# A change to a kernel

A Trainium2 kernel in raw Bass. Each change is traced through the code before it is run; then its result is given, and at the end why.

## The inputs

From the reference program:

~~~python
D_MODEL = 1024
BATCH = 1
SEQ = 512
DEPTH = 1
EPS = 1e-6
D_FF = 4 * D_MODEL
M_HEADS = 4
M_DV = D_MODEL // 8
M_DQK = M_DV // 2
M_CONV = 5
M_CHUNK = 128
A_HEADS = 4
A_NOPE = D_MODEL // 8
A_ROPE = D_MODEL // 16
A_DV = D_MODEL // 8
A_DH = A_NOPE + A_ROPE
Q_LORA = D_MODEL // 4
KV_LORA = D_MODEL // 8
ROPE_THETA = 10000.0
Q_BLOCK = 128
M_QK_W = M_HEADS * M_DQK
M_V_W = M_HEADS * M_DV
N_GATES = 4 * M_HEADS
D_MIX = M_HEADS * M_DV + A_HEADS * A_DV
IN_WIDTHS = (M_QK_W, M_QK_W, M_V_W, M_V_W, N_GATES, Q_LORA, KV_LORA, A_ROPE)
D_IN = M_QK_W * 2 + M_V_W * 2 + N_GATES + Q_LORA + KV_LORA + A_ROPE
MIX_WIDTH = D_MODEL
RET_HEADS = 4
RET_DK = MIX_WIDTH // (2 * RET_HEADS)
RET_DV = MIX_WIDTH // (2 * RET_HEADS)
RET_WIDTH = RET_HEADS * RET_DV
RET_CHUNK = 128
DIFF_HEADS = 4
DIFF_DQK = MIX_WIDTH // (4 * DIFF_HEADS)
DIFF_DV = 2 * DIFF_DQK
DIFF_WIDTH = DIFF_HEADS * DIFF_DV
IN_COLS = sum(IN_SPLITS)
IN_OFFSETS = [int(o) for o in np.cumsum(IN_SPLITS)[:-1]]
def setup_inputs(seed=0):
    out = dict(first_inputs(seed))
    for name, value in second_inputs(seed + 1).items():
        if name != "x":
            out[name + "_2"] = value
    return out
def setup_inputs(seed=0):
    import zlib
    import numpy as np
    out = dict(_drawn_inputs(seed))
    spreads = {}
    factors = {'g_mix_norm': 3.108,
     'conv_b': 23.535,
     'g_mlstm_out': 4.918,
     'g_cq': 8.0,
     'g_ckv': 8.0,
     'g_q': 8.0,
     'g_k': 8.0,
     'norm_mix_g_2': 3.096,
     'diff_subln_g_2': 34.26,
     'norm_ffn_g_2': 22.719,
     'final_norm_g_2': 7.124,
     'g_ffn_norm': 3.625}
    for name, (base, spread) in spreads.items():
        noise = np.random.default_rng([zlib.crc32(name.encode()), seed]).standard_normal(out[name].shape)
        drawn = base * np.exp(spread * noise) if base else spread * noise
        out[name] = __import__('jax').numpy.asarray(drawn.astype(out[name].dtype))
    for name, factor in factors.items():
        out[name] = (out[name] * factor).astype(out[name].dtype)
    return out
~~~

## The kernel

This version passes the check below. Parts that the changes do not touch are left out, as marked.

~~~python
from contextlib import ExitStack
import numpy as np
import concourse.bass as bass
from concourse import mybir
F32 = mybir.dt.float32
BF16 = mybir.dt.bfloat16
U32 = mybir.dt.uint32
I32 = mybir.dt.int32
ALU = mybir.AluOpType
ACT = mybir.ActivationFunctionType
AX = mybir.AxisListType
P = 128
T = 512
NT = T // P
D = 1024
KD = D // P
EPS = 1e-6
H = 4
DQK = 64
DV = 128
NC = T // P
TAPS = 5
A_NOPE, A_ROPE = 128, 64
A_DH = A_NOPE + A_ROPE
Q_LORA, KV_LORA = 256, 128
N_GATES = 16
D_FF = 4096
TAIL = N_GATES + Q_LORA + KV_LORA + A_ROPE
C_CQ, C_CKV, C_KPE = N_GATES, N_GATES + Q_LORA, N_GATES + Q_LORA + KV_LORA
ROWS = 36
RET_DK = 128
DIFF_D = 64
P_HEADS = 8
# ... lines 34 to 37 left out
CW = 512
FF_GROUPS = D_FF // CW
EX_GROUPS = N_KEYS // 4
RING = 4
# ... lines 42 to 60 left out
    at, cols = 0, []
# ... lines 62 to 78 left out
    def did(self, instruction):
        instruction.then_inc(self.sem, 1)
        self.n += 1
    def wait(self):
        self.eng.wait_ge(self.sem, self.n)
def build(nc, ins, out):
    ctx = ExitStack()
    with ctx:
        def sbuf(name, shape, dt=F32):
            return ctx.enter_context(nc.sbuf_tensor(name, shape, dt))
        def sem(name):
            return ctx.enter_context(nc.semaphore(name))
        x_sb = sbuf("x_sb", [P, NT, D])
        consts = sbuf("consts", [P, TABLE.shape[1]])
        ring = sbuf("ring", [P, RING, 4096])
        split = sbuf("split", [P, 2, 2, 4096], BF16)
        arena = sbuf("arena", [P, 20480])
        gains = sbuf("gains", [P, 64])
        small = sbuf("small", [P, 624])
        bcast = sbuf("bcast", [P, 1024])
        u_split = sbuf("u_split", [P, 2, 4096], BF16)
        ps = ctx.enter_context(nc.psum_tensor("ps", [P, 8, 512], F32))
# ... lines 101 to 104 left out
        ident = const("ident")
        iota = const("iota")
        mask = [const("mask_fw"), const("mask_bw")]
        def bank(i):
            return ps[:, i, :]
        def part(base, at, *shape, dt=F32):
            n = 1
            for s in shape:
                n *= s
            words = n if dt is not BF16 else n // 2
            a = base[:, at:at + words]
            if dt is not F32:
                a = a.bitcast(dt)
            if len(shape) > 1:
                names = "abcd"[:len(shape)]
                a = a.rearrange("p (%s) -> p %s" % (" ".join(names), " ".join(names)),
                                **dict(zip(names, shape)))
            return a
# ... lines 123 to 129 left out
        sumsq = small[:, 0:32]
        mean_eps = small[:, 32:64]
        rstd = small[:, 64:96]
        minus_half = small[:, 96:128]
        prev_max = small[:, 128:132]
        dec_rows = small[:, 132:136]
        dec_cols = small[:, 136:168].rearrange("p (a b) -> p a b", a=8)
        den = small[:, 168:176].rearrange("p (a b) -> p a b", a=2)
        den_t = small[:, 176:184].rearrange("p (a b) -> p a b", a=2)
        den_r = small[:, 184:192].rearrange("p (a b) -> p a b", a=2)
        row_max = small[:, 192:224]
        row_nmax = small[:, 224:256]
        row_sum = small[:, 256:288]
# ... lines 143 to 162 stand in the diff
        gate_cols = part(split_words, 5632, 4, NC, ROWS)
        conv_rows = part(split_words, 6208, T)
        state = part(split_words, 6720, 2, 3, 132)
        k_dec = part(split_words, 7512, 2, 3, DQK)
        conv_w = part(split_words, 7896, 4, 8)
        ones = part(split_words, 7936, P)
        qk_sumsq = small[:, 512:544].rearrange("p (t h) -> p t h", t=NT)
# ... lines 170 to 180 stand in the diff
        turns = part(u_room, 128, NT, A_ROPE // 2)
        angle_c = part(u_room, 256, NT, A_ROPE // 2)
# ... lines 183 to 189 stand in the diff
        xT_lo = part(arena, 6144, KD, T, dt=BF16)
        xn = part(arena, 0, NT, D)
        relu = part(arena, 8192, 2, T)
        hid = part(arena, 9216, 2, T)
# ... lines 194 to 197 left out
        rv = part(arena, 12288, NT, H * DV)
        rg = part(arena, 14336, NT, H * DV)
        dqT = part(arena, 16384, H, T)
        dkT = part(arena, 0, H, T)
        dv2 = part(arena, 2048, NT, H, DV)
        y2 = part(u_room, 0, NT, D)
# ... lines 204 to 267 left out
        sums_6 = [bcast[:, 0:512], bcast[:, 512:1024]]
        sums_7 = [small[:, 112:624], arena[:, 15872:16384]]
        split_flat = split[:, :, :, :].rearrange("p s h n -> p (s h n)")
        out_gain = part(arena, 0, D)
# ... lines 272 to 277 stand in the diff
        ring_in = [sem(f"ring_in{i}") for i in range(RING)]
        filled = sem("filled")
        own_v, own_a, own_p = sem("own_v"), sem("own_a"), sem("own_p")
        ssq_done, rstd_done = sem("ssq_done"), sem("rstd_done")
        xn_done, turned, turned_hi, turned_lo = sem("xn_done"), sem("turned"), sem("turned_hi"), sem("turned_lo")
        mm_done, mm_out = sem("mm_done"), sem("mm_out")
# ... lines 284 to 287 left out
        rows_ready, rows_exp, cols_turned, cols_done = sem("rows_ready"), sem("rows_exp"), sem("cols_turned"), sem("cols_done")
        scores_done, decay_in, decay_exp, probs_done = sem("scores_done"), sem("decay_in"), sem("decay_exp"), sem("probs_done")
        kdec_done, kv_done, state_done = sem("kdec_done"), sem("kv_done"), sem("state_done")
        num_done, num_out, inter_done, head_out = sem("num_done"), sem("num_out"), sem("inter_done"), sem("head_out")
# ... lines 292 to 303 left out
        dif_scores, dif_max, dif_exp, dif_probs, dif_turned, dif_out, dif_pv, dif_y = (
            sem(f"dif_{n}") for n in ("scores", "max", "exp", "probs", "turned", "out", "pv", "y"))
# ... lines 306 to 331 left out
        Z_ORDER = (3, 0, 1, 2)
# ... lines 333 to 375 left out
        def v_block(slot, e, c):
            return ring[:, slot, :].rearrange("p (b e d) -> p e b d", b=2, e=2)[:, e, :, c * 512:(c + 1) * 512]
# ... lines 378 to 380 left out
            at = 8192 + c * 4096 + h * 2048
            return split_flat[:, at:at + 2048].rearrange("p (j d) -> p j d", j=4)
        def pair_banks(p):
# ... lines 384 to 390 stand in the diff
            if stage == "out":
                return (0, 1, 4, 5)[k % 4]
            return ((0, 1, 6, 7, 4, 5, 0, 1) if stage == "mix2" else (0, 1, 4, 5, 6, 7, 0, 1))[k]
        def gate_banks(k):
            return ps[:, 2 * (k % 2):2 * (k % 2) + 2, :].rearrange("p b (t n) -> p (b t) n", t=4)
# ... lines 396 to 398 left out
        def _(sp):
            for t in range(NT):
                sp.dma_start(x_sb[:, t, :], ins["x"][0, t * P:(t + 1) * P, :]).then_inc(x_in[t], 16)
            sp.wait_ge(filled, 4)
            sp.dma_start(gains[:, G_MIX:G_MIX + KD], ins["g_mix_norm"][0].rearrange("(p k) -> p k", k=KD)).then_inc(mix_in, 16)
            sp.dma_start(ident, ins["table"][:, 0:P]).then_inc(mix_in, 16)
            sp.dma_start(pos_rows[0:NT, :].bitcast(I32), ins["positions"][0].rearrange("(t p) -> t p", p=P)).then_inc(mix_in, 16)
            w_in = ins["w_in"][0].rearrange("(p k) n -> p k n", k=KD)
            for p, c in enumerate(Z_ORDER):
                n = z_width(c)
                sp.dma_start(ring_chunk(p, n), w_in[:, :, c * CW:c * CW + n]).then_inc(ring_in[p], 16)
                if p == 0:
                    sp.dma_start(consts[:, P:], ins["table"][:, P:]).then_inc(const_in, 16)
                    sp.dma_start(conv_rows[0:TAPS, :], ins["conv_w"][0]).then_inc(small_in, 16)
                    sp.dma_start(conv_rows[TAPS:TAPS + 1, :], ins["conv_b"]).then_inc(small_in, 16)
                    sp.dma_start(gate_bias, ins["b_gates"].to_broadcast([P, 16])).then_inc(small_in, 16)
# ... lines 415 to 429 left out
                    sp.dma_start(rope_gain[:, 0, :], ins["g_q"][0:1, P:A_DH].to_broadcast([P, A_ROPE])).then_inc(small_in, 16)
                    sp.dma_start(rope_gain[:, 1, :], ins["g_k"][0:1, P:A_DH].to_broadcast([P, A_ROPE])).then_inc(small_in, 16)
                    sp.dma_start(lam_in, ins["diff_lambda_2"].to_broadcast([P, 4, DIFF_D])).then_inc(small_in, 16)
            sp.wait_ge(mm_done, 4)
            sp.dma_start(ring[:, 0, 0:1536].rearrange("p (k n) -> p k n", k=2),
                         ins["w_uq"][0].rearrange("(p k) n -> p k n", k=2)).then_inc(ring_in[0], 16)
            sp.dma_start(ring[:, 0, 1536:2560], ins["w_ukv"][0]).then_inc(ring_in[0], 16)
            w_out = ins["w_out"][0].rearrange("(p k) n -> p k n", k=KD)
            def load_out(c):
                sp.dma_start(ring_chunk(5 + c), w_out[:, :, c * CW:(c + 1) * CW]).then_inc(ring_in[1 + c], 16)
            w_ff1 = ins["w_ff1"][0].rearrange("(p k) n -> p k n", k=KD)
            w_ff2 = ins["w_ff2"][0].rearrange("(g p j) n -> g p (j n)", p=P, j=4)
            def load_ff1(g, slot):
# ... lines 443 to 454 stand in the diff
            peer_v = ins["peer_v_2"][0].rearrange("(p j) d -> p (j d)", p=P)
            def pre_load(n):
                if n >= 2:
                    sp.wait_ge(pre_lo, n - 1)
                sp.dma_start(pre_rows[:, n % 2, :], peer_u[:, n * D:(n + 1) * D]).then_inc(pre_in[n % 2], 16)
# ... lines 460 to 466 left out
            def pre_store(n):
                b = n % 2
                sp.wait_ge(pre_across[b], 32 * (n // 2) + 32)
                sp.dma_start(turned_dram[n // 4, :, n % 4 * 2 * D:(n % 4 + 1) * 2 * D],
# ... lines 471 to 503 left out
            def load_rows(table, g, slot):
                sp.dma_start(ring[:, slot, :], table[:, bass.ds(g * (4 * D), 4 * D)]).then_inc(ring_in[slot], 16)
# ... lines 506 to 509 left out
            def load_turned(g):
                for b in range(2):
                    sp.wait_ge(pre_stored[b], 32 * (g + 1))
                sp.dma_start(ring[:, g % RING, :].bitcast(BF16), turned_dram[g, :, :]).then_inc(ring_in[g % RING], 16)
# ... lines 514 to 525 left out
            def turn_rows(half):
                for h in range(2):
                    sp.dma_start_transpose(turned_u[:, h, 2 * half:2 * half + 2, :, :].rearrange("p j k e -> p (j k) e"),
                                           u_split[:, h, half * 2 * D:(half + 1) * 2 * D]).then_inc(u_across[half], 16)
# ... lines 530 to 602 left out
            sp.dma_start(out_gain, ins["final_norm_g_2"].unsqueeze(0).to_broadcast([P, D])).then_inc(out_gain_in, 16)
            for t in range(NT):
                sp.wait_ge(out_ready, t + 1)
                sp.dma_start(out[0, t * P:(t + 1) * P, :], out_rows[:, t, :]).then_inc(out_stored, 16)
            sp.wait_ge(out_stored, 16 * NT)
        @block.gpsimd
        def _(pool):
# ... lines 610 to 616 stand in the diff
            pool.memset(dec_rows, 0.0).then_inc(filled, 1)
            pool.memset(conv_in[:, :, 0:2], 0.0).then_inc(filled, 1)
            pool.memset(conv_in[:, :, T + 2:T + 4], 0.0).then_inc(filled, 1)
            def inverse_rms(n, width, ssq_count, at=0):
# ... lines 621 to 625 left out
            pool.wait_ge(filled, 9)
            for t in range(NT):
                inverse_rms(1, D, t + 1, t)
            pool.wait_ge(ssq_done, 3 * NT)
            own.did(pool.tensor_scalar(mean_eps[:, 16:20], sumsq[:, 16:20], 1.0 / Q_LORA, EPS, ALU.mult, ALU.add))
# ... lines 631 to 634 left out
            for t in range(NT):
                if t >= 2:
                    pool.wait_ge(qk_turned, t - 1)
                pool.tensor_copy(qk_tok[:, t % 2, H:2 * H, A_NOPE:A_DH],
                                 tail[:, t, C_KPE:TAIL].unsqueeze(1).to_broadcast([P, H, A_ROPE])).then_inc(pe_put, 1)
# ... lines 640 to 654 left out
            def split_low(s, s4):
                pool.wait_ge(w_hi, s + 1)
                pool.tensor_tensor(split[:, s4 % 2, 1, :], ring[:, (s4 + 5) % RING, :], split[:, s4 % 2, 0, :], ALU.subtract).then_inc(w_lo, 1)
# ... lines 658 to 691 left out
            def decayed_queries(h):
                if h >= 2:
                    pool.wait_ge(ret_o, h - 1)
                pool.tensor_tensor(ret_q[:, h % 2, :, :], rqT[:, h, :].rearrange("p (c i) -> p c i", c=NC),
                                   const("cross", h=H, i=P)[:, h, :].unsqueeze(1).to_broadcast([P, NC, P]), ALU.mult).then_inc(ret_qx, 1)
            for s in (22, 23, 24):
                split_low_quarters(s)
            pool.wait_ge(mm_out, MM["in2"] + 16)
# ... lines 700 to 732 left out
            def sums(t):
# ... lines 734 to 740 left out
                pool.tensor_tensor(sums_[:, :, 72:80], first[:, :, 8:16], second[:, :, 0:1].to_broadcast([P, P_HEADS, 8]), ALU.add).then_inc(cands, 1)
# ... lines 742 to 800 left out
            for q in range(4):
                cols = slice(q * 1024, (q + 1) * 1024)
                low_done = pool.tensor_tensor(u_split[:, 1, cols], ring[:, 1, cols], u_split[:, 0, cols], ALU.subtract)
            low_done.then_inc(w_lo, 1)
            for t in range(NT):
                inverse_rms(1, D, 73 + t, t)
        @block.scalar
        def _(act):
            own = Steps(act, own_a)
            squares = Steps(act, ssq_done)
            def sum_squares(src, spare, column):
                if squares.n:
                    squares.wait()
# ... lines 814 to 820 stand in the diff
                act.activation(hT[:, k, :], bank(first_bank(k)), ACT.Copy, scale=gains[:, G_MIX + k:G_MIX + k + 1]).then_inc(turned_hi, 1)
            act.wait_ge(angles, 2)
            act.activation(sin_t, angle, ACT.Sin).then_inc(rotary, 1)
            act.activation(cos_t, angle_c, ACT.Sin).then_inc(rotary, 1)
            act.wait_ge(mm_out, 4)
            for t in range(NT):
                sum_squares(tail[:, t, C_CQ:C_CKV], latent_sq, 16 + t)
            for t in range(NT):
# ... lines 829 to 835 stand in the diff
            def row_exp(i):
                r = (inter_row, em_row, w_row)[i]
                act.wait_ge(rows_ready, 2 + i)
                act.activation(r[0:ROWS, :], r[0:ROWS, :], ACT.Exp).then_inc(rows_exp, 1)
            def values_out(t):
                act.wait_ge(qk_put, t + 1)
                for b in range(2):
                    act.activation(v2[:, t, 2 * b:2 * b + 2, :], bank(4 + b).rearrange("p (h n) -> p h n", h=2)[:, :, A_NOPE:],
                                   ACT.Copy).then_inc(v_put, 1)
# ... lines 845 to 859 left out
            act.activation(t_row[0:ROWS, :], t_row[0:ROWS, :], ACT.Ln, bias=1.0).then_inc(f_log, 1)
            z_out(5)
            z_out(6)
            for i, b in enumerate((0, 1, 4)):
                act.wait_ge(turned, TURN["latent"] + i + 1)
                dst, gain = (cqT[:, i, :], G_CQ + i) if i < 2 else (ckvT, G_CKV)
                act.activation(dst, bank(b), ACT.Copy, scale=gains[:, gain:gain + 1]).then_inc(turned_hi, 1)
# ... lines 867 to 869 left out
            for t in range(NT):
# ... lines 871 to 873 left out
                if t == 1:
                    for f in range(2):
                        act.wait_ge(ktok_turned, f + 1)
                        act.activation(k_tok[:, :, f * P:(f + 1) * P], bank(6 + f).rearrange("p (t c) -> p t c", t=NT), ACT.Copy).then_inc(ktok_done, 1)
# ... lines 878 to 884 left out
            act.wait_ge(mm_out, 16)
            act.activation(o1, o1, ACT.Sigmoid).then_inc(o_sig, 1)
# ... lines 887 to 892 left out
            def out_high(c):
                act.wait_ge(ring_in[1 + c], arrived(1 + c, 1))
                act.activation(split[:, c, 0, :], ring[:, 1 + c, :], ACT.Copy).then_inc(w_hi, 1)
            for h in range(H):
                act.wait_ge(decay_in, h + 1)
                act.activation(decay, decay, ACT.Exp).then_inc(decay_exp, 1)
                attend_exp(4 * h)
                attend_exp(4 * h + 1)
                act.wait_ge(num_done, h + 1)
# ... lines 902 to 908 stand in the diff
                act.wait_ge(head_out, h + 1)
                for t in range(NT):
                    if h == H - 1 and t == 2:
                        attend_exp(4 * h + 3)
                    sum_squares(y1[:, t, h * DV:(h + 1) * DV], u_row[:, 0:P], h * NT + t)
# ... lines 914 to 931 left out
            def split_high(s, s4, rounds):
# ... lines 933 to 936 left out
                act.activation(split[:, s4 % 2, 0, :], ring[:, j4, :], ACT.Copy).then_inc(w_hi, 1)
            def turned_high(stage, gain, hi=xT_hi):
                for k in range(KD):
                    act.wait_ge(turned, TURN[stage] + k + 1)
                    act.activation(hi[:, k, :], bank(turn_bank(stage, k)), ACT.Copy, scale=gains[:, gain + k:gain + k + 1]).then_inc(turned_hi, 1)
            turned_high("out", G_Y1)
            split_high(2, 2, 1)
            for t in range(NT):
                act.wait_ge(mm_out, MM["out"] + NT + t + 1)
# ... lines 946 to 951 left out
            def pre_high(n2, b):
# ... lines 953 to 955 left out
                act.activation(pre_split[:, b, 0, :], pre_rows[:, b, :], ACT.Copy).then_inc(pre_hi, 1)
# ... lines 957 to 1000 left out
            def in2_out(n):
                act.wait_ge(mm_done, MM["in2"] + n + 1)
                act.activation(in2_place(*divmod(n, 4)), bank(2 + n % 2), ACT.Silu if n >= 24 else ACT.Copy).then_inc(mm_out, 1)
# ... lines 1004 to 1007 left out
            for i in range(H * NT):
# ... lines 1009 to 1013 left out
                if i == 0:
                    act.wait_ge(mm_out, MM["in2"] + 12)
# ... lines 1016 to 1026 left out
            def decayed_keys(i):
# ... lines 1028 to 1030 left out
                act.activation(ret_k[:, i % 2, :, :], bank(1).rearrange("p (c d) -> p c d", c=NC), ACT.Copy, scale=kdec[:, i:i + 1]).then_inc(ret_kd, 1)
# ... lines 1032 to 1035 left out
            def y2_high(n):
                k = Y2_BLOCKS[n]
                act.wait_ge(turned, TURN["out2"] + n + 1)
                act.activation(y2T[0][k], bank(Y2_BANKS[n]), ACT.Copy, scale=gains[:, G_Y2 + k:G_Y2 + k + 1]).then_inc(turned_hi, 1)
            def keys_across(b):
                act.wait_ge(keys_turned, b + 1)
                act.activation(keysT[:, 4 * b:4 * b + 4, :], bank(4 + b % 2).rearrange("p (g n) -> p g n", g=4), ACT.Copy).then_inc(keys_out, 1)
# ... lines 1043 to 1069 left out
            for t in range(NT):
                act.wait_ge(mm_out, MM["wq"] - NT + t + 1)
# ... lines 1072 to 1076 left out
            for n in range(16):
# ... lines 1078 to 1082 left out
                act.activation(half_q[:, n % 2, :], bank(2 + n % 2), ACT.Copy).then_inc(mm_out, 1)
# ... lines 1084 to 1114 left out
            def half_highs(i):
                slot, rounds = v_place(2 * i)
                act.wait_ge(ring_in[slot], arrived(slot, rounds))
                for c in range(2):
                    if i >= 1:
                        product_summed(act, 2 * i - 1, 5 + c)
                    src = ring[:, slot, :].rearrange("p (j d) -> p j d", j=4)[:, :, c * 512:(c + 1) * 512]
# ... lines 1122 to 1247 left out
            for j in range(4):
# ... lines 1249 to 1251 left out
                act.activation(last_hi[:, j, :], up_bank(j), ACT.Copy).then_inc(whole_hi_done, 1)
# ... lines 1253 to 1256 left out
            act.activation(u_split[:, 0, :], ring[:, slot, :], ACT.Copy).then_inc(w_hi, 1)
# ... lines 1258 to 1261 left out
        def _(pe):
# ... lines 1263 to 1276 left out
            def z_steps(n, first, last):
# ... lines 1278 to 1282 left out
                if n >= 2:
                    pe.wait_ge(mm_out, n - 1)
# ... lines 1285 to 1323 left out
            pe.transpose(bank(6)[:, 0:NT], pos_f[0:NT, :], ident[0:NT, 0:NT]).then_inc(pos_turned, 1)
# ... lines 1325 to 1347 left out
            for t in range(NT):
# ... lines 1349 to 1356 left out
                if t == 3:
# ... lines 1358 to 1366 left out
                    pe.wait_ge(rows_ready, 5)
                    for d in range(2):
                        for h in range(H):
                            r = 32 * d + h
                            mm = pe.matmul(bank(7)[:, 256 + (d * H + h) * NC:256 + (d * H + h + 1) * NC], ident[0:ROWS, r:r + 1].to_broadcast([ROWS, P]),
                                           dec_rows[0:ROWS, :], start=True, stop=True)
# ... lines 1373 to 1378 left out
                    project(t + 1)
            z_steps(15, 6, KD)
            def mlstm_scores(h):
                at = (h % 2) * DQK
# ... lines 1383 to 1405 stand in the diff
                pe.wait_ge(state_done, h + 1)
# ... lines 1407 to 1418 stand in the diff
                        mm = pe.matmul(bank(2 + d)[:, i * 129:(i + 1) * 129], qkT[at:at + DQK, h // 2, c * P:(c + 1) * P],
                                       state[at:at + DQK, d, i, 0:129], start=True, stop=True)
                mm.then_inc(inter_done, 1)
            def attend_score(i):
# ... lines 1423 to 1425 left out
                at = slice(h % 2 * A_ROPE, (h % 2 + 1) * A_ROPE)
# ... lines 1427 to 1429 left out
            def attend_turn(n):
# ... lines 1431 to 1433 left out
                for i in range(NT):
                    mm = pe.transpose(bank(6)[:, i * P:(i + 1) * P], att[:, n % 2, i * P:(i + 1) * P], ident)
# ... lines 1436 to 1500 left out
            def linear_chunk(s, done_before, feature_rows, hi=xT_hi, lo=xT_lo, turning=None, late=None, turned_next=False):
# ... lines 1502 to 1504 left out
                for r in range(4):
                    n = done_before + r
                    pe.wait_ge(mm_out, n - 1)
# ... lines 1508 to 1562 left out
            def in2_matmuls(first, last):
                for m in range(first, last):
                    n, step = divmod(m, 24)
                    c, r = divmod(n, 4)
                    s = S_IN2 + 3 + c
                    if step == 0:
# ... lines 1569 to 1571 left out
                        pe.wait_ge(mm_out, MM["in2"] + 11 + n)
# ... lines 1573 to 1605 left out
            pe.wait_ge(mm_out, MM["in2"] + 12)
# ... lines 1607 to 1628 left out
            def ret_value(h):
# ... lines 1630 to 1634 left out
                for c in range(NC):
                    dst = bank(5)[:, c * P:(c + 1) * P]
# ... lines 1637 to 1776 left out
            def gate_step(n):
# ... lines 1778 to 1780 left out
                for t in range(HB):
                    h, a, b = HB * n // HT % HOTS, (HB * n % HT + t) // 2, t % 2
                    dst = gate_banks(n)[:, t, :]
# ... lines 1784 to 1859 left out
        def _(dve):
# ... lines 1861 to 1896 left out
            dve.wait_ge(mm_out, 4)
            dve.wait_ge(small_in, 16 * SMALLS)
            for d in range(2):
                for kind in range(2):
                    at = (2 * d + kind) * H
                    dve.tensor_tensor(gate_pad[:, :, kind, 32 * d:32 * d + H], tail[:, :, at:at + H],
                                      gate_bias[:, at:at + H].unsqueeze(1).to_broadcast([P, NT, H]), ALU.add).then_inc(gates_padded, 1)
            dve.wait_ge(conv_turned, 1)
            own.did(dve.tensor_copy(conv_w[:, :, 0:6], bank(4)[:, 0:32].rearrange("p (f t) -> p f t", f=4)[:, :, 0:6]))
            R = slice(0, ROWS)
            DIR = (slice(0, H), slice(32, 32 + H))
            dve.wait_ge(rstd_done, 5)
            for t in range(NT):
                dve.tensor_scalar(tail[:, t, C_CQ:C_CKV], tail[:, t, C_CQ:C_CKV], rstd[:, 16 + t:17 + t], None, ALU.mult).then_inc(latent_done, 1)
                dve.tensor_scalar(tail[:, t, C_CKV:C_KPE], tail[:, t, C_CKV:C_KPE], rstd[:, 20 + t:21 + t], None, ALU.mult).then_inc(latent_done, 1)
# ... lines 1912 to 1916 left out
            for f in range(4):
                dve.wait_ge(mm_out, 5 + f)
                own.did(dve.tensor_scalar(qkT[:, f, :], conv_in[:, f, 0:T], conv_w[:, f, 0:1], conv_w[:, f, 5:6], ALU.mult, ALU.add))
                for i in range(1, TAPS):
                    own.wait()
                    step = dve.scalar_tensor_tensor(qkT[:, f, :], conv_in[:, f, i:i + T], conv_w[:, f, i:i + 1], qkT[:, f, :], ALU.mult, ALU.add)
                    if i < TAPS - 1:
                        own.did(step)
                    else:
                        step.then_inc(conv_done, 1)
# ... lines 1927 to 1956 left out
            def exponents():
                dve.tensor_scalar(negm_row[R, :], m_row[R, :], -1.0, None, ALU.mult).then_inc(rows_ready, 1)
                for c in range(NC):
                    s = slice(c * P, (c + 1) * P)
                    step = dve.tensor_scalar(inter_row[R, s], m_row[R, s], -1.0, prev_max[R, c:c + 1], ALU.mult, ALU.add)
                    if c < NC - 1:
                        own.did(step)
                    else:
                        step.then_inc(rows_ready, 1)
                dve.wait_ge(rows_ready, 1)
                dve.tensor_tensor(em_row[R, :], negm_row[R, :], b_row[R, :], ALU.subtract).then_inc(rows_ready, 1)
            def key_exponents():
                own.did(dve.memset(w_row[R, :], 0.0))
                own.wait()
                for d in range(2):
                    for c in range(NC):
                        s = slice(c * P, (c + 1) * P)
                        last = c * P + (P - 1 if d == 0 else 0)
                        step = dve.tensor_scalar(w_row[DIR[d], s], c_row[DIR[d], s], m_row[DIR[d], last:last + 1], None, ALU.subtract)
                        if (d, c) != (1, NC - 1):
                            own.did(step)
                        else:
                            step.then_inc(rows_ready, 1)
            def decays():
                dve.wait_ge(rows_exp, 1)
                own.did(dve.tensor_copy(dec_rows[DIR[0], :], inter_row[DIR[0], P - 1:T:P]))
                dve.tensor_copy(dec_rows[DIR[1], :], inter_row[DIR[1], 0:T:P]).then_inc(rows_ready, 1)
            for t in range(NT):
# ... lines 1985 to 2023 left out
                dve.tensor_tensor(rot[:, :, half:], rot[:, :, half:], rot_t, ALU.add).then_inc(qk_rotated, 1)
                if t == 3:
# ... lines 2026 to 2028 left out
                    dve.tensor_scalar(gate_cols[:, 1, :, :], bank(6)[:, w:2 * w].rearrange("p (c r) -> p c r", c=NC), DQK ** -0.5, None, ALU.mult).then_inc(cols_done, 1)
# ... lines 2030 to 2040 left out
            def attend(i):
# ... lines 2042 to 2052 left out
                if i >= 2:
# ... lines 2054 to 2058 left out
                    dve.tensor_scalar(y1[:, q, 512 + h * DV:512 + (h + 1) * DV], bank(7)[:, 0:DV],
                                      row_inv[:, n:n + 1], None, ALU.mult).then_inc(att_norm, 1)
            def head_rows(h):
                dve.wait_ge(rstd_done, 6 + h)
                v = slice(h * DV, (h + 1) * DV)
                for t in range(NT):
                    dve.scalar_tensor_tensor(y1[:, t, v], y1[:, t, v], rstd[:, h * NT + t:h * NT + t + 1], o1[:, t, v],
                                             ALU.mult, ALU.mult).then_inc(y_ready, 1)
            for h in range(H):
                at = (h % 2) * DQK
                dirs = (h, 32 + h)
                if h >= 1:
                    dve.wait_ge(kv_done, h)
                for d in range(2):
                    for i in range(3):
# ... lines 2074 to 2083 stand in the diff
                dve.wait_ge(kv_done, h + 1)
                if h >= 1:
                    dve.wait_ge(inter_done, h)
                for i in range(3):
                    for d in range(2):
                        j = i if d == 0 else 2 - i
                        src = bank(4 + d)[at:at + DQK, j * 129:(j + 1) * 129]
                        dst = state[at:at + DQK, d, j, 0:129]
                        if i == 0:
                            step = dve.tensor_copy(dst, src)
                        else:
                            before = j - 1 if d == 0 else j + 1
                            chunk = j if d == 0 else j + 1
                            step = dve.scalar_tensor_tensor(dst, state[at:at + DQK, d, before, 0:129],
                                                            dec_cols[at:at + DQK, d * H + h, chunk:chunk + 1], src, ALU.mult, ALU.add)
                        if (i, d) == (2, 1):
                            step.then_inc(state_done, 1)
                        else:
                            own.did(step)
# ... lines 2103 to 2108 stand in the diff
                attend(4 * h + 1)
# ... lines 2110 to 2117 stand in the diff
                    inter = bank(2 + d)[:, 0:387].rearrange("p (i v) -> p i v", i=3)
                    col = gate_cols[:, 1, :, dirs[d]]
                    own.did(dve.tensor_tensor(den_t[:, d, first:first + 3], inter[:, :, P], col[:, first:first + 3], ALU.mult))
                    for i in range(3):
                        c = i + first
                        step = dve.scalar_tensor_tensor(num[:, d, c, :], inter[:, i, 0:P], gate_cols[:, 1, c, dirs[d]:dirs[d] + 1],
                                                        num[:, d, c, :], ALU.mult, ALU.add)
                        if (d, i) == (1, 2):
                            step.then_inc(head_read, 1)
                        else:
                            own.did(step)
# ... lines 2129 to 2131 left out
                for d in range(2):
                    first = 1 - d
                    own.did(dve.tensor_tensor(den[:, d, first:first + 3], den[:, d, first:first + 3], den_t[:, d, first:first + 3], ALU.add))
# ... lines 2135 to 2145 left out
                for c in range(NC):
                    step = dve.scalar_tensor_tensor(y1[:, c, h * DV:(h + 1) * DV], num[:, 1, c, :], den_r[:, 1, c:c + 1],
                                                    y1[:, c, h * DV:(h + 1) * DV], ALU.mult, ALU.add)
                step.then_inc(head_out, 1)
# ... lines 2150 to 2160 left out
            def add_linear(done_before, rstd_count, banks=(2, 3) * 4):
                for n in range(8):
                    c, t = divmod(n, NT)
                    dve.wait_ge(mm_done, done_before + n + 1)
                    dst = x_sb[:, t, c * CW:(c + 1) * CW]
                    dve.tensor_tensor(dst, bank(banks[n]), dst, ALU.add).then_inc(mm_out, 1)
# ... lines 2167 to 2169 left out
            def norm_row(rstd_count, t):
                dve.wait_ge(rstd_done, rstd_count + t)
                dve.tensor_scalar(xn[:, t, :], x_sb[:, t, :], rstd[:, t:t + 1], None, ALU.mult).then_inc(xn_done, 1)
# ... lines 2173 to 2184 left out
            def ff_accumulate(g, rstd_count=None):
                for b in range(8):
# ... lines 2187 to 2190 left out
                    dst = x_sb[:, t, c * 512:(c + 1) * 512]
                    dve.tensor_tensor(dst, bank(4 + b % 2), dst, ALU.add).then_inc(ff_add, 1)
# ... lines 2193 to 2210 left out
            for n in range(12):
                dve.wait_ge(mm_done, MM["in2"] + n + 1)
                src, dst = bank(2 + n % 2), in2_place(*divmod(n, 4))
                if n < 4:
                    dve.tensor_scalar(dst, src, DIFF_D ** -0.5, None, ALU.mult).then_inc(mm_out, 1)
                else:
                    dve.tensor_copy(dst, src).then_inc(mm_out, 1)
# ... lines 2218 to 2223 left out
            def decayed_scores(i):
# ... lines 2225 to 2227 left out
                dve.tensor_tensor(ret_in[:, i % 2, :, :], bank(0).rearrange("p (c i) -> p c i", c=NC),
                                  intra[:, i, :].unsqueeze(1).to_broadcast([P, NC, P]), ALU.mult).then_inc(ret_a, 1)
            def ret_rows(h):
                dve.wait_ge(ret_o, h + 1)
                dve.tensor_copy(y2[:, :, h * DV:(h + 1) * DV], bank(5).rearrange("p (t v) -> p t v", t=NT)).then_inc(ret_y, 1)
# ... lines 2233 to 2253 left out
            for i in range(H * NT + 3):
# ... lines 2255 to 2271 left out
                if i >= 3:
# ... lines 2273 to 2275 left out
                    dve.tensor_copy(y2[:, q, 512 + h * DV:512 + (h + 1) * DV], bank(7)[:, 0:DV]).then_inc(dif_y, 1)
# ... lines 2277 to 2294 left out
            def gated_row(h, t):
                dve.wait_ge(rstd_done, 19 + h)
                dve.wait_ge(mm_out, MM["in2"] + 25 + t)
# ... lines 2298 to 2334 left out
            def top16(values, best, index, rest, groups, wait_for, signal):
# ... lines 2336 to 2346 left out
                for g in range(groups):
                    step = dve.max_index(index(g)[:, 8:16], best(g)[:, 8:16], rest(g))
# ... lines 2349 to 2384 left out
            for t in range(NT):
# ... lines 2386 to 2391 left out
                for match, pick in ((match0, pick_1), (match1, pick_2)):
                    step = dve.tensor_reduce(pick[:, t, :].rearrange("p (h k) -> p h k", h=P_HEADS), match, AX.X, ALU.add)
# ... lines 2394 to 2429 left out
            def add_whole(s, n):
                c, t = divmod(n, 4)
                dve.wait_ge(ex_b, outputs(s) + n + 2)
                dst = x_sb[:, t, c * 512:(c + 1) * 512]
                dve.tensor_tensor(dst, down_bank(outputs(s) + n), dst, ALU.add).then_inc(ex_add, 1)
            def add_part(s, n, first_bank):
                i, r = divmod(n, 2)
                dve.wait_ge(ex_b, outputs(s) + (n + 2))
                dst = (sums_1[r], sums_5[r], x_sb[:, r, 0:512], sums_7[r], x_sb[:, r, 512:1024], sums_6[r], x_sb[:, 2 + r, 0:512])[i]
                src = down_bank(first_bank + n)
# ... lines 2440 to 2535 left out
            def add_one(s, n):
# ... lines 2537 to 2543 left out
                dst = x_sb[:, t, c * 512:(c + 1) * 512]
# ... lines 2545 to 2571 left out
~~~

## The check

Each version is built for the chip and then run in the instruction-level simulator with its race detector on. The run must end, and the outputs must be finite and agree with the reference within bounds. A version can fail by a data race, a semaphore race, a deadlock, NaN or inf, wrong values, a read of memory that it has not written, or a refusal by the build. The simulator fills memory that was never written with NaN and refuses most reads of bytes that still belong to an earlier tile. The race detector takes semaphore waits and drains, with what follows from them, as order. Queue order serves between TensorE's matmuls and transposes, except in the row-tile case below; on another engine it does not order a compute instruction's write after an earlier compute instruction's read, whatever the distance. It also counts as data races, when nothing orders them, two engines on one PSUM bank and 32-partition quadrant, reads included; two matmuls from different row tiles of one tiling mode into one bank and quadrant; and two Pool instructions in which different Q7 cores both read or both write the same 16 partitions, the cores being counted from each operand's start partition. A wait on an engine's compute instruction covers its earlier compute instructions. Most reads of SBUF or PSUM bytes last written under another tensor's name are refused, padding included.

## Change 1, to the kernel above

~~~diff
--- before.py
+++ after.py
@@ -143,20 +143,20 @@
         row_inv = small[:, 288:320]
         lam = small[:, 320:328]
         pos = small[:, 328:332]
-        one_col = small[:, 332:333]
         pos_rows = small[:, 336:464]
         hT = part(arena, 0, KD, T)
         y1 = part(arena, 0, NT, D)
         conv_in = part(arena, 4096, 4, T + 4)
+        spread_max = part(ring[:, 2, :], 0, 2, H, T)
         qkT = part(arena, 6160, 4, T)
-        v1 = part(arena, 8208, NT, H * DV)
-        o1 = part(arena, 10256, NT, H * DV)
-        k_tok = part(arena, 12304, NT, H * DQK)
-        tail = part(arena, 13328, NT, TAIL)
-        xn1 = part(arena, 15184, NT, D)
-        decay = part(arena, 15184, 2, NC * P)
-        probs = part(arena, 16208, 2, NC, P)
-        num = part(arena, 17232, 2, NC, DV)
+        v1 = part(arena, 8208, NT, H, DV + 1)
+        o1 = part(arena, 10272, NT, H * DV)
+        k_tok = part(arena, 12320, NT, H * DQK)
+        tail = part(arena, 13344, NT, TAIL)
+        xn1 = part(arena, 15200, NT, D)
+        decay = part(arena, 15200, 2, NC * P)
+        probs = part(arena, 16224, 2, NC, P)
+        num = part(arena, 17248, 2, NC, DV)
         rows = [part(split_words, 512 * i, T) for i in range(10)]
         lf_row, b_row, c_row, m_row, t_row, inter_row, em_row, w_row, negm_row, u_row = rows
         gate_pad = part(split_words, 5120, NT, 2, 64)
@@ -170,11 +170,11 @@
         qk_rstd = small[:, 544:576].rearrange("p (t h) -> p t h", t=NT)
         qk_mean = small[:, 576:608].rearrange("p (t h) -> p t h", t=NT)
         u_room = u_split[:, :, :].rearrange("p h n -> p (h n)").bitcast(F32)
-        cqT = part(arena, 15184, 2, T)
-        ckvT = part(arena, 16208, T)
-        rot = part(arena, 16720, 2 * H, A_ROPE)
-        rot_t = part(arena, 17232, 2 * H, A_ROPE // 2)
-        latent_sq = part(arena, 17488, Q_LORA)
+        cqT = part(arena, 15200, 2, T)
+        ckvT = part(arena, 16224, T)
+        rot = part(arena, 16736, 2 * H, A_ROPE)
+        rot_t = part(arena, 17248, 2 * H, A_ROPE // 2)
+        latent_sq = part(arena, 17504, Q_LORA)
         qk_tok = part(ring[:, 1, :], 0, 2, 2 * H, A_DH)
         qk_sq = part(ring[:, 0, :], 2560, 2 * H, A_DH)
         angle = part(u_room, 0, NT, A_ROPE // 2)
@@ -183,7 +183,7 @@
         pos_f = part(u_room, 384, P)
         nopeT = part(u_room, 0, 2 * H, T)
         ropeT = part(arena, 4096, H, T)
-        v2 = part(arena, 18256, NT, H, DV)
+        v2 = part(arena, 18272, NT, H, DV)
         att = part(ring[:, 0, :], 0, 2, T)
         attT = part(ring[:, 0, :], 1024, 2, T)
         xT_hi = part(arena, 4096, KD, T, dt=BF16)
@@ -272,6 +272,7 @@
         out_rows = part(arena, 4096, NT, D)
         gelu_dram = nc.dram_tensor("early_activations", (P, EARLY, 4, T), F32, kind="Internal").ap()
         turned_dram = nc.dram_tensor("turned_table", (PRE, P, 8 * D), BF16, kind="Internal").ap()
+        maxima_dram = nc.dram_tensor("head_maxima", (2 * H, T), F32, kind="Internal").ap()
         gate_dram = nc.dram_tensor("gate_matrix", (P, T // TB, N_KEYS, TB), F32, kind="Internal").ap()
         x_in = [sem(f"x_in{t}") for t in range(NT)]
         const_in, small_in, mix_in = sem("const_in"), sem("small_in"), sem("mix_in")
@@ -384,7 +385,7 @@
             return ps[:, (6, 4)[p]:(6, 4)[p] + 2, :].rearrange("p b (h t) -> p b h t", h=2)
         def z_place(n):
             p, r = divmod(n, 4)
-            return (conv_in[:, r, 2:T + 2], v1[:, r, :], o1[:, r, :], tail[:, r, :])[Z_ORDER[p]]
+            return (conv_in[:, r, 2:T + 2], v1[:, r, :, 0:DV], o1[:, r, :], tail[:, r, :])[Z_ORDER[p]]
         def first_bank(k):
             return (2, 3, 0, 1, 4, 5, 6, 7)[k]
         def turn_bank(stage, k):
@@ -443,12 +444,20 @@
                 sp.dma_start(ring_chunk(slot), w_ff1[:, :, bass.ds(g * CW, CW)]).then_inc(ring_in[slot], 16)
             def load_ff2(g, slot):
                 sp.dma_start(ring[:, slot, :], w_ff2[bass.ds(g, 1)].rearrange("g p n -> (g p) n")).then_inc(ring_in[slot], 16)
+            sp.wait_ge(rows_ready, 1)
+            for d in range(2):
+                sp.dma_start(maxima_dram[d * H:(d + 1) * H, :], negm_row[32 * d:32 * d + H, :]).then_inc(const_in, 16)
             sp.wait_ge(mm_done, 12)
-            load_out(1)
+            sp.wait_ge(const_in, 48)
+            for d in range(2):
+                sp.dma_start(spread_max[:, d, :, :].rearrange("p h t -> p (h t)"),
+                             maxima_dram[d * H:(d + 1) * H, :].rearrange("h t -> (h t)").unsqueeze(0).to_broadcast([P, H * T])).then_inc(const_in, 16)
             sp.wait_ge(mm_done, 16)
             load_ff1(0, 3)
             sp.wait_ge(qk_turned, NT)
             load_out(0)
+            sp.wait_ge(decay_in, H)
+            load_out(1)
             sp.wait_ge(att_pv, H * NT)
             load_ff1(1, 0)
             peer_u = ins["peer_u_2"][0].rearrange("(p j) d -> p (j d)", p=P)
@@ -610,7 +619,7 @@
             own = Steps(pool, own_p)
             pool.memset(minus_half, -0.5).then_inc(filled, 1)
             pool.memset(ones, 1.0).then_inc(filled, 1)
-            pool.memset(one_col, 1.0).then_inc(filled, 1)
+            pool.memset(v1[:, :, :, DV:DV + 1], 1.0).then_inc(filled, 1)
             pool.memset(gains[:, :], 1.0).then_inc(filled, 1)
             pool.memset(gate_pad, 0.0).then_inc(filled, 1)
             pool.memset(prev_max, 0.0).then_inc(filled, 1)
@@ -814,7 +823,7 @@
                 squares.did(act.activation(spare, src, ACT.Square, accum_out=sumsq[:, column:column + 1]))
             for t in range(NT):
                 act.wait_ge(x_in[t], 16)
-                sum_squares(x_sb[:, t, :], v1[:, 0:2, :].rearrange("p a b -> p (a b)"), t)
+                sum_squares(x_sb[:, t, :], o1[:, 0:2, :].rearrange("p a b -> p (a b)"), t)
             act.wait_ge(mix_in, 48)
             for k in range(KD):
                 act.wait_ge(turned, k + 1)
@@ -829,7 +838,10 @@
                 sum_squares(tail[:, t, C_CKV:C_KPE], latent_sq[:, 0:KV_LORA], 20 + t)
             def z_out(n):
                 act.wait_ge(mm_done, n + 1)
-                act.activation(z_place(n), bank(2 + n % 2), ACT.Copy).then_inc(mm_out, 1)
+                src = bank(2 + n % 2)
+                if Z_ORDER[n // 4] == 1:
+                    src = src.rearrange("p (h v) -> p h v", h=H)
+                act.activation(z_place(n), src, ACT.Copy).then_inc(mm_out, 1)
             def conv_silu(f):
                 act.wait_ge(conv_done, f + 1)
                 act.activation(qkT[:, f, :], qkT[:, f, :], ACT.Silu).then_inc(qk_done, 1)
@@ -902,7 +914,10 @@
                 if h >= 1:
                     act.wait_ge(head_out, h)
                 for d in range(2):
-                    act.activation(num[:, d, :, :], bank(4 + d).rearrange("p (c v) -> p c v", c=NC), ACT.Copy).then_inc(num_out, 1)
+                    act.activation(num[:, d, 0:NC - 1, :], bank(4 + d)[:, 0:387].rearrange("p (c v) -> p c v", c=NC - 1)[:, :, 0:DV],
+                                   ACT.Copy).then_inc(num_out, 1)
+                act.activation(num[:, :, NC - 1, :], bank(0)[:, 0:258].rearrange("p (d v) -> p d v", d=2)[:, :, 0:DV],
+                               ACT.Copy).then_inc(num_out, 1)
                 attend_exp(4 * h + 2)
                 if h < H - 1:
                     attend_exp(4 * h + 3)
@@ -1383,23 +1398,16 @@
                 for c in range(NC):
                     mm = pe.matmul(bank(0)[:, c * P:(c + 1) * P], qkT[at:at + DQK, 2 + h // 2, c * P:(c + 1) * P],
                                    qkT[at:at + DQK, h // 2, c * P:(c + 1) * P], start=True, stop=True)
-                for d in range(2):
-                    r = 32 * d + h
-                    if h == 0:
-                        pe.wait_ge(mm_out, 15 + d)
-                    mm = pe.matmul(bank(2 + d), ident[0:ROWS, r:r + 1].to_broadcast([ROWS, P]), negm_row[0:ROWS, :], start=True, stop=True)
                 mm.then_inc(scores_done, 1)
             def head_update(h):
                 at = (h % 2) * DQK
                 pe.wait_ge(kdec_done, h + 1)
                 if h >= 1:
-                    pe.wait_ge(num_out, 2 * h)
+                    pe.wait_ge(num_out, 3 * h)
                 for d in range(2):
                     for i in range(3):
                         c = i + d
-                        pe.matmul(bank(4 + d)[at:at + DQK, i * 129:i * 129 + P], k_dec[:, d, i, :], v1[:, c, h * DV:(h + 1) * DV],
-                                  start=True, stop=True)
-                        mm = pe.matmul(bank(4 + d)[at:at + DQK, i * 129 + P:i * 129 + 129], k_dec[:, d, i, :], one_col,
+                        mm = pe.matmul(bank(4 + d)[at:at + DQK, i * 129:(i + 1) * 129], k_dec[:, d, i, :], v1[:, c, h, :],
                                        start=True, stop=True)
                 mm.then_inc(kv_done, 1)
             def head_values(h):
@@ -1407,12 +1415,13 @@
                 pe.wait_ge(probs_done, 2 * h + 2)
                 for d in range(2):
                     for c in range(NC):
-                        pe.matmul(bank(4 + d)[:, c * P:(c + 1) * P], probs[:, d, c, :], v1[:, c, h * DV:(h + 1) * DV],
-                                  start=True, stop=True)
-                        mm = pe.matmul(bank(0)[:, d * NC + c:d * NC + c + 1], probs[:, d, c, :], one_col, start=True, stop=True)
+                        dst, at = (bank(4 + d), c) if c < NC - 1 else (bank(0), d)
+                        mm = pe.matmul(dst[:, at * 129:(at + 1) * 129], probs[:, d, c, :], v1[:, c, h, :], start=True, stop=True)
                 mm.then_inc(num_done, 1)
             def head_inter(h):
                 at = (h % 2) * DQK
+                if h == 0:
+                    pe.wait_ge(mm_out, 16)
                 for d in range(2):
                     for i in range(3):
                         c = i + 1 - d
@@ -2074,10 +2083,11 @@
                         step = dve.tensor_scalar(k_dec[:, d, i, :], k_tok[:, i + d, h * DQK:(h + 1) * DQK],
                                                  gate_cols[:, 3, i + d, dirs[d]:dirs[d] + 1], None, ALU.mult)
                 step.then_inc(kdec_done, 1)
-                dve.wait_ge(scores_done, h + 1)
+                if h == 0:
+                    dve.wait_ge(const_in, 80)
                 for d in range(2):
                     for c in range(NC):
-                        step = dve.scalar_tensor_tensor(decay[:, d, c * P:(c + 1) * P], bank(2 + d)[:, c * P:(c + 1) * P],
+                        step = dve.scalar_tensor_tensor(decay[:, d, c * P:(c + 1) * P], spread_max[:, d, h, c * P:(c + 1) * P],
                                                         gate_cols[:, 0, c, dirs[d]:dirs[d] + 1], mask[d], ALU.add, ALU.add)
                 step.then_inc(decay_in, 1)
                 attend(4 * h)
@@ -2103,6 +2113,7 @@
                     if i < 2:
                         own.wait()
                 dve.wait_ge(decay_exp, h + 1)
+                dve.wait_ge(scores_done, h + 1)
                 for d in range(2):
                     dve.scalar_tensor_tensor(probs[:, d, :, :].rearrange("p c t -> p (c t)"), bank(0), DQK ** -0.5, decay[:, d, :],
                                              ALU.mult, ALU.mult).then_inc(probs_done, 1)
@@ -2110,8 +2121,9 @@
                 if h >= 1:
                     head_rows(h - 1)
                 dve.wait_ge(num_done, h + 1)
-                own.did(dve.tensor_copy(den, bank(0)[:, 0:8].rearrange("p (a b) -> p a b", a=2)))
-                dve.wait_ge(num_out, 2 * h + 2)
+                own.did(dve.tensor_copy(den[:, :, 0:NC - 1], ps[:, 4:6, 0:387].rearrange("p a (c v) -> p a c v", c=NC - 1)[:, :, :, DV]))
+                own.did(dve.tensor_copy(den[:, :, NC - 1], bank(0)[:, 0:258].rearrange("p (d v) -> p d v", d=2)[:, :, DV]))
+                dve.wait_ge(num_out, 3 * h + 3)
                 dve.wait_ge(inter_done, h + 1)
                 for d in range(2):
                     first = 1 - d
~~~

### Trace

1. Hunks in order.
- `one_col` dropped; `spread_max` [2,H,T] laid over `ring[:, 2, :]`; `v1` widened to [NT,H,129]; `o1` to `num` shift by 16 words.
- `cqT`, `ckvT`, `rot`, `rot_t`, `latent_sq`, `v2` shift by 16.
- New DRAM tensor `maxima_dram` (8, 512).
- `z_place` returns `v1[:, r, :, 0:DV]`.
- SP: two stores and two broadcast loads on `const_in`; `load_out(1)` moved behind `decay_in >= H`.
- Pool: memset of the ones column of `v1`.
- ACT: square scratch moved to `o1`; `z_out` source reshaped; `num` copied by three activations from banks 4, 5, 0.
- PE: broadcast matmuls into banks 2, 3 and their `mm_out` waits removed; 129-wide matmuls; `num_out` wait `3 * h`; `mm_out >= 16` in `head_inter(0)`.
- DVE: `scores_done` wait moved down; `const_in >= 80`; `decay` built from `spread_max`; `den` copied from banks 4, 5, 0; `num_out` wait `3 * h + 3`.

2. Arena words. `v1` 8208+2064=10272; `o1` ends 12320, `k_tok` 13344, `tail` 13344+4·464=15200. `xn1` ends 19296. `decay` ends 16224, `probs` 17248, `num` 18272, where `v2` starts and runs to 20320 ≤ 20480. `rot` 16736+512=17248; `rot_t` ends 17504; `latent_sq` ends 17760. Offsets fit and overlaps keep their old pattern. `spread_max` is 2·4·512=4096 words, exactly one slot.

3. Do the `const_in` counts hold? The table load gives 16, the stores 48, the loads 80. SP waits for 48 before issuing the loads, so 48 is the full total of three DMAs, and 80 is the full total of five. This also orders the DRAM stores before the loads. Any earlier wait of `const_in >= 16` lies in left-out lines. It is unambiguous only if it precedes `rows_ready` reaching 1, which cannot be read here.

4. Is ring slot 2 free for `spread_max`? `w_in` piece p=2 feeds z steps 8 to 11, and `sp.wait_ge(mm_done, 12)` precedes the loads. DVE reads `spread_max` up to head 3, and the last `decay` step raises `decay_in` to 4. `load_out(1)` writes chunk 6, signalling `ring_in[2]`, after `sp.wait_ge(decay_in, H)`. `out_high(1)` still counts `arrived(2, 1)`, since the spread loads use `const_in`. This closes.

5. Can SP deadlock? `rows_ready >= 1` comes from `exponents()`, which depends on the gate columns of `tail` (`mm_out >= 4`). SP holds back `load_ff1(0, 3)`, `load_out(0)` and later loads, none of which feed the head loop in the printed lines. `decay_in` reaching 4 depends on DVE, ACT and PE alone. No cycle shows.

6. Ones column. `filled` still counts the same number of memsets, so `wait_ge(filled, 9)` is unchanged. The old scratch write to `v1[:, 0:2, :]` would have overwritten the ones; it now goes to `o1`, 1024 words, rewritten later by `z_out(12..15)`. `z_out` writes only `0:DV` of each 129-word group. The fp32 stride is legal in SBUF.

7. Removed waits. The `mm_out >= 15 + d` waits protected banks 2 and 3 from ACT's z copies; `head_inter(0)` now waits for 16 before writing them. For h ≥ 1, `head_inter` writes banks 2, 3 after `head_values` has waited `state_done >= h + 1`, which DVE raises after its reads of `inter` for head h−1. In DVE, `decay` for head h overwrites what its own `probs` step of h−1 read. `dve.wait_ge(kv_done, h)` does not cover that, and the old cover came through `scores_done`. Whether the waits in `attend` supply it is left out. DVE's wait on `inter_done >= h` for head h−1's tail follows PE's `probs_done >= 2h` wait if `head_inter` follows `head_values`, which would close it.

8. Matmul shapes. `head_update` writes columns 0..386 of banks 4, 5, within 512. `head_values` places c=0,1,2 at 0, 129, 258 in bank 4+d and c=3 at d·129 in bank 0. Each has `start=True, stop=True` and accumulates nothing, so cleared written-bits do no harm. Column DV of each group is the row sum, matching `den`.

9. Who reads banks 4 and 5 after `num_done`? For h=0, ACT passes `act.wait_ge(num_done, 1)` and at once issues `act.activation(num[:, d, 0:NC - 1, :], bank(4 + d)[:, 0:387]...)` for d=0, 1, all 128 partitions. DVE passes `dve.wait_ge(num_done, h + 1)` and at once issues `tensor_copy(den[:, :, 0:NC - 1], ps[:, 4:6, 0:387]...)`, also all partitions. `dve.wait_ge(num_out, 3 * h + 3)` comes after both copies.

10. Does anything earlier order them? Before its wait DVE runs `attend(4 * h + 1)`, tied to `attend_exp(4 * h)` and `attend_exp(4 * h + 1)`, which ACT issues before its `num_done` wait. `head_rows` is skipped at h=0. ACT's `head_out` wait is skipped at h=0, and for later heads covers only head h−1. The lines between are printed in the diff context and hold no further wait. So both engines are released by the same increment. In the old code DVE read bank 0 only and ACT banks 4, 5 only. Now both read banks 4 and 5, and bank 0 as well: ACT's third activation against DVE's second copy. The Trainium skill, "PSUM — Partial Sum Buffer", states that two engines on one bank and quadrant collide even when both only read and touch disjoint columns. The check counts this as a data race.

11. Bank 0 for the next head. `mlstm_scores(h+1)` overwrites bank 0, which ACT now reads too. Where it is called, and under which waits, is left out. This is at most a second race, later than step 10.

12. Weighing. Layout, semaphore totals and operands give no build refusal or deadlock in the printed lines. The early `const_in` question of step 3 rests on unseen lines. The unordered ScalarE and VectorE reads of banks 4, 5 and 0 are unordered on every schedule and are reached at head 0. The forecast is failure by a PSUM bank data race.

Verdict before the run: it fails with a data race (chance of passing: 3 in 100).

### Result

The version failed with a data race.

~~~text
PsumBankConflict: PSUM bank conflict (core 0): Activation READ(ps) and the earlier DVE READ(ps) both use PSUM bank 4, partitions 0-31, and nothing orders them: the earlier instruction is DVE instruction #192 and engine Activation is only synchronized with DVE instructions through #190.
Prior Instruction I-14971 : DVE TensorCopy wait:S[num_done]>=1 out=[dt.float32@small_set+168:[[624, 128], [4, 2], [1, 3]]] in=[dt.float32@ps_set+2176:[[4096, 128], [512, 2], [129, 3]]]  update:S[own_v]++1
Current Instruction I-2088 : ACT Activation wait:S[num_done]>=1 out=[dt.float32@arena_set+17248:[[20480, 128], [1, 384]]] in=[dt.float32@ps_set+2048:[[4096, 128], [129, 3], [1, 128]], 0, 1, 0] func=ActivationFunctionType.Copy  update:S[num_out]++1
~~~

## Trying a fix

Steps 9 and 10 found this: DVE TensorCopy #192 into `den` and the ACT copy into `num` both read bank 4 behind `num_done` >= 1. The repair must order both `den` copies after all three ACT reads; moving up the existing `num_out` wait covers banks 4, 5 and 0.

~~~diff
--- before.py
+++ after.py
@@ -2122,7 +2122,7 @@
                     head_rows(h - 1)
                 dve.wait_ge(num_done, h + 1)
+                dve.wait_ge(num_out, 3 * h + 3)
                 own.did(dve.tensor_copy(den[:, :, 0:NC - 1], ps[:, 4:6, 0:387].rearrange("p a (c v) -> p a c v", c=NC - 1)[:, :, :, DV]))
                 own.did(dve.tensor_copy(den[:, :, NC - 1], bank(0)[:, 0:258].rearrange("p (d v) -> p d v", d=2)[:, :, DV]))
-                dve.wait_ge(num_out, 3 * h + 3)
                 dve.wait_ge(inter_done, h + 1)
                 for d in range(2):
~~~

The count 3 * h + 3 includes ACT's bank 0 read, so DVE enters only when all three are complete. ACT's three reads for the same head need nothing from these copies, so no cycle arises. The next `head_update` waits for `kdec_done`, which follows the copies on DVE. The next `mlstm_scores` into bank 0 is likely covered by a later DVE semaphore, but its wait is left out. Unseen `const_in`, `num_out` or `out_high` orderings could hide a second fault; passing is more likely. Chance of passing: 80 in 100.

The patched version passed the check.

The run confirms that lifting the `num_out` wait removes the reported conflict and that no other fault shows; the patched version was not run on a chip. The patch cures the fault, giving up the overlap of both `den` copies with ACT's `num` copies. The try's statement that the repair must order both `den` copies after all three ACT reads is too strict: a count of `3 * h + 2` would suffice for the copy from banks 4 and 5, and ordering ACT's reads after DVE's copies would also separate the two engines. The `mlstm_scores` cover was called likely, from left-out lines.

## Why change 1 failed

The rule comes from the Trainium skill, "PSUM — Partial Sum Buffer": two engines on one bank and quadrant collide, reads against reads and disjoint columns included. Before the change the shared `num_done` release was harmless, because DVE read bank 0 while ACT read banks 4 and 5. On a chip the harm comes when the reads overlap: that page reports a collision error and wrong read data.

The trace in hindsight. Steps 9 and 10 decided it. Step 7 is wrong to trace the old cover of the `decay` rewrite to `scores_done` alone and to leave the new cover to unprinted lines. In both versions `head_values(h - 1)` waits for `probs_done >= 2h` before it raises `num_done` to h, and DVE waits for that count before it starts head h.

Step 5 is wrong that `decay_in` reaching 4 depends on DVE, ACT and PE alone: DVE waits for `const_in >= 80`, which the spread loads issued by SP raise. Those loads stand before SP's wait for `decay_in` in its queue, so this dependency makes no cycle.

Step 3 is too strict in its "only if". An early wait for `const_in >= 16` is also safe when the stores are ordered after the table load's increments, which are the ones that the wait counts.

Step 10's tie of `attend` to `attend_exp` rested on left-out lines; the message confirms that ACT was synchronized with DVE only through #190.

The doubt in step 3 (early `const_in` wait) concerns lines that the patched version keeps unchanged, and the checker finds no fault there. The doubt in step 11 (bank 0 under `mlstm_scores`) stays open for the failing version: the moved wait puts ACT's bank 0 read before DVE's, so in the patched version any order after DVE's read covers ACT's too.

To carry over. When a change moves a PSUM read to another bank, list every read or write by another engine of that bank and 32-partition quadrant, and check that a wait on completion, or what follows from such waits, orders each of them before or after the moved read, even for disjoint columns.
